# A change to a kernel

A Trainium2 kernel in raw Bass. Each change is traced through the code before it is run; then its result is given, and at the end why.

## The inputs

From the reference program:

~~~python
D_MODEL = 1024
BATCH = 1
SEQ = 256
DEPTH = 2
GRID_W = 64
CTX_LEN = 256
CHUNK = 64
SHORT_CONV = 3
GLA_HEADS = 4
GLA_DK = 128
GLA_DV = 256
GLA_GATE_RANK = 16
GLA_GATE_TAU = 16.0
SSD_HEADS = 16
SSD_HEADDIM = 64
SSD_STATE = 128
SSD_GROUPS = 2
DT_MIN = 0.001
DT_MAX = 0.1
CONF_CH = D_MODEL
CONF_KERNEL = 31
GDN_HEADS = 8
GDN_DK = 128
GDN_DV = 128
N_EXPERTS = 16
EC_CAPACITY = 2
EXPERT_FF = D_MODEL
GLA_QK = GLA_HEADS * GLA_DK
GLA_V = GLA_HEADS * GLA_DV
SSD_INNER = SSD_HEADS * SSD_HEADDIM
SSD_BC = SSD_GROUPS * SSD_STATE
GDN_QK = GDN_HEADS * GDN_DK
GDN_V = GDN_HEADS * GDN_DV
AB_SPLITS = (GLA_QK, GLA_QK, GLA_V, GLA_V, 2 * GLA_GATE_RANK, SSD_INNER, SSD_INNER, SSD_BC, SSD_BC, 2 * SSD_HEADS)
IN_AB = 2 * GLA_QK + 2 * GLA_V + 2 * GLA_GATE_RANK + 2 * SSD_INNER + 2 * SSD_BC + 2 * SSD_HEADS
AB_MIX = GLA_V + SSD_INNER
CD_SPLITS = (CONF_CH, CONF_CH, GDN_QK, GDN_QK, GDN_V, GDN_V, 2 * GDN_HEADS, 2 * GDN_HEADS)
CD_MIX = CONF_CH + GDN_V
~~~

The reference program's inputs, by name, type and shape:

~~~text
x: float32 [1, 256, 1024]
c: float32 [1, 1024]
ctx: float32 [1, 256, 1024]
c_ctx: float32 [1024]
mod_w: float32 [2, 1024, 6144]
mod_b: float32 [2, 6144]
norm1_g: float32 [2, 1024]
norm2_g: float32 [2, 1024]
ab_w_in: float32 [1, 1024, 5696]
ab_b_in: float32 [1, 5696]
ab_w_out: float32 [1, 2048, 1024]
ab_b_out: float32 [1, 1024]
gla_w_gate2: float32 [1, 2, 16, 512]
gla_b_gate2: float32 [1, 2, 512]
gla_norm_g: float32 [1, 1024]
ssd_conv_w: float32 [1, 3, 1536]
ssd_conv_b: float32 [1, 1536]
ssd_dt_bias: float32 [1, 2, 16]
ssd_a_log: float32 [1, 2, 16]
ssd_d: float32 [1, 16]
ssd_norm_g: float32 [1, 1024]
cd_w_in: float32 [1, 1024, 6176]
cd_b_in: float32 [1, 6176]
cd_w_out: float32 [1, 2048, 1024]
cd_b_out: float32 [1, 1024]
conf_dw_w: float32 [1, 31, 1024]
conf_dw_b: float32 [1, 1024]
conf_ln_g: float32 [1, 1024]
conf_ln_b: float32 [1, 1024]
gdn_conv_w: float32 [1, 3, 3072]
gdn_a_log: float32 [1, 2, 8]
gdn_dt_bias: float32 [1, 2, 8]
gdn_norm_g: float32 [1, 1024]
moe_router: float32 [2, 1024, 16]
moe_w1: float32 [2, 16, 1024, 1024]
moe_w3: float32 [2, 16, 1024, 1024]
moe_w2: float32 [2, 16, 1024, 1024]
final_norm_g: float32 [1024]
~~~

## The kernel

This version passes the check below. Parts that the changes do not touch are left out, as marked.

~~~python
from contextlib import ExitStack
import concourse.bass as bass
from concourse import mybir
ALU = mybir.AluOpType
ACT = mybir.ActivationFunctionType
F32 = mybir.dt.float32
I32 = mybir.dt.int32
BF16 = mybir.dt.bfloat16
AX = mybir.AxisListType
P = 128
D = 1024
KD = D // P
SEQ = 256
T = 2 * SEQ
NT = T // P
# ... lines 16 to 22 left out
E, CAP = 16, 32
# ... lines 24 to 43 left out
CD_HALVES = {9: (1, 0), 18: (1, 1), 28: (2, 0), 32: (2, 1)}
# ... lines 45 to 70 left out
    def mod(layer, r):
        return [(f"mod{layer}{r}", i, 1) for i in range(2)]
# ... lines 73 to 80 left out
    halves = mod(1, 1) + mod(1, 2)
# ... lines 82 to 86 left out
NORM_ACT = 6
# ... lines 88 to 91 left out
        self.groups = weight_groups()
# ... lines 93 to 100 left out
def hybrid_backbone(nc, A, out):
    rg = Ring()
    assert tuple(rg.place[rg.first[f"moe{layer}"]] % RING for layer in range(2)) == MOE_SLOT
    with ExitStack() as ctx:
        def sem(name):
            return ctx.enter_context(nc.semaphore(name))
        def sb(name, shape, dt=F32, stack=ctx):
            return stack.enter_context(nc.sbuf_tensor(name, shape, dt))
        bank01 = ctx.enter_context(nc.psum_tensor("bank01", [P, 2, 512], F32))
        bank23 = ctx.enter_context(nc.psum_tensor("bank23", [P, 2, 512], F32))
        ps = [bank01[:, 0, :], bank01[:, 1, :], bank23[:, 0, :], bank23[:, 1, :]] \
# ... lines 112 to 114 left out
        hT = sb("hT", [P, KD, T])
        cols = sb("cols", [P, NCOLS])
        modT = sb("modT", [P, 2, 12, 4, 2])
        afac = sb("afac", [P, 2, 2, KD, 2])
        ident = sb("ident", [P, P])
        ones = sb("ones", [P, P])
        m_far = sb("m_far", [P, 2, P], BF16)
        identb = sb("identb", [P, P], BF16)
        rst64 = sb("rst64", [P, T])
        rst128 = sb("rst128", [P, T])
        small = sb("small", [P, T])
        rstd = sb("rstd", [P, T])
        iota1 = sb("iota1", [P, CAP])
        gbias = sb("gbias", [P, KD, 2])
        act_c = sb("act_c", [P, KD, 32])
# ... lines 130 to 135 stand in the diff
            return modT[:, layer, 2 * part + k // 4, k % 4, s:s + 1]
        with ExitStack() as st:
# ... lines 138 to 160 left out
            with ExitStack() as s2:
# ... lines 162 to 168 left out
                s_in = sb("s_in", [P, 3, T], F32, s2)
                row1 = sb("row1", [P, T], F32, s2)
# ... lines 171 to 176 stand in the diff
                dskI = hT[:, 0:4, :].rearrange("p a (b c) -> p (a b) c", c=P)
                wv = [mrow[:, :], rstd[:, :]]
# ... lines 179 to 181 left out
        with ExitStack() as st:
            xgs = sb("xgs", [P, 2, 2, KD, P], F32, st)
            htok = sb("htok", [P, NT, D], F32, st)
# ... lines 185 to 189 left out
            router = rst64[:, 0:KD * 32].rearrange("p (k e) -> p k e", e=32)
            aff = sb("aff", [P, NT, E], F32, st)
            affc = sb("affc", [P, 2, 48], F32, st)
# ... lines 193 to 195 left out
            lgT = pgate[:, 0, 0, 0:P]
# ... lines 197 to 199 left out
            xg = [[xgs[:, b, s, :, :] for s in range(2)] for b in range(2)]
            yex = [pgate[:, s, :, :].rearrange("p a b -> p (a b)") for s in range(2)]
            sil = [small[:, :], mrow[:, :]]
        with ExitStack() as st:
# ... lines 204 to 215 left out
            pmask = sb("pmask", [P, 5, 64], F32, st)
# ... lines 217 to 222 stand in the diff
            cacc2 = wk[:, 3:5, :]
            gsig = [rstd[:, 256 * i:256 * i + 256] for i in range(2)]
# ... lines 225 to 251 left out
        w_used = sem("w_used")
# ... lines 253 to 257 left out
        S = {}
        def sg(name):
            if name not in S:
                S[name] = sem(name)
            return S[name]
# ... lines 263 to 268 left out
        def ring_quarters(layer, gi, q, n=1):
            at = ring_place(layer, gi, q) % (4 * RING)
            return ring[:, :, :, :].rearrange("p a b n -> p (a b) n")[:, at:at + n, :].rearrange("p b n -> p (b n)")
        def load_experts(sp, first, layer):
# ... lines 273 to 281 left out
            def free(gi, q):
                g, k = order[order.index((gi, q)) - 4 * RING]
                if k == 3:
                    sp.wait_ge(w_used, first + g + 1)
                else:
                    sp.wait_ge(sg("quarter_used"), 36 * Q * layer + 3 * g + k + 1)
            if layer == 0:
                sp.wait_ge(sg("ssd_y"), 8)
                sp.dma_start(early[:, :], part(last, 0, 4096)).then_inc(early_in, 16)
                sp.wait_ge(sg("prod_done"), out_product(2, 7))
                half_of(0, 0)
                sp.wait_ge(w_used, first - RING + 1)
                half_of(0, 2)
# ... lines 295 to 301 stand in the diff
                whole(0)
# ... lines 303 to 308 left out
                sp.dma_start(hT[:, :, 0:SEQ], part(RING, 0, 2048).rearrange("p (k t) -> p k t", t=SEQ)).then_inc(spare_in, 16)
# ... lines 310 to 313 left out
                sp.wait_ge(w_used, first + 2 - RING + 1)
                half_of(2, 2)
                sp.wait_ge(sg("x_ready"), 3)
# ... lines 317 to 323 stand in the diff
            for gi in range(RING, 12 * Q):
# ... lines 325 to 366 left out
        PLAN = {"gla": plan("gla", AB_GLA, GLA_KINDS, "ab_b", 0), "ssd": plan("ssd", AB_SSD, SSD_KINDS, "ab_b", len(AB_GLA)),
                "cd": plan("cd", CD_ALL, CD_KINDS, "cd_b", 0)}
        PAIRS = [PLAN["gla"][j:j + 2] for j in range(1, 17, 2)] + [PLAN["ssd"][j:j + 2] for j in range(0, 20, 2)]
# ... lines 370 to 386 left out
        def mixed(u, n):
            return (0 if u < GLA_PAIRS else 12) + 4 * u + n
# ... lines 389 to 392 left out
        def out_product(v, n):
            return 7 * len(PAIRS) + OUT_ORDER.index((v, n)) + 1
# ... lines 395 to 398 left out
        def out_part(v, n):
            if n in (1, 5):
                return (small if n == 1 else sqb)[:, SEQ * (v % 2):SEQ * (v % 2) + SEQ]
# ... lines 402 to 408 stand in the diff
        mixed_out = {1: [bmc[:, i, SEQ * j:SEQ * j + SEQ] for i in range(2) for j in range(2)]
# ... lines 410 to 415 left out
        def out_weights(c):
            return slot(rg.first["about"] + c // 4)[:, c % 4, :].rearrange("p (k c) -> p k c", k=16)
# ... lines 418 to 445 left out
        def norm_tokens(cw, g):
            n = cw // 4
# ... lines 448 to 456 stand in the diff
            return 16 * layer + 2 * len(streams) * q + b
        @block.sync
        def _(sp):
# ... lines 460 to 469 left out
            for half in range(2):
                sp.wait_ge(sg("out_ready"), half + 1)
                sp.dma_start(out.rearrange("(k p) t -> p k t", p=P)[:, 4 * half:4 * half + 4, :],
                             hT[:, 4 * half:4 * half + 4, SEQ:T]).then_inc(sg("out_written"), 16)
            sp.wait_ge(sg("out_written"), 32)
        @block.tensor
        def _(pe):
            mm = nc.tensor.matmul
            def group_in(n):
                pe.wait_ge(landed[n % RING], rg.landed[n])
# ... lines 480 to 486 stand in the diff
                    pe.wait_ge(sg("mod_row_copied"), 3 * layer + r)
                for kh in halves:
                    if layer == 0 and r == 0 and kh == 1:
                        keep_warm(14, 0)
                    n = rg.at[f"mod{layer}{r}", kh]
                    group_in(n)
                    w = slot(n).rearrange("p g (k n) -> p g k n", k=4)
                    for k in range(4):
                        for g in range(4):
# ... lines 496 to 510 stand in the diff
                    nc.tensor.transpose(ps[7][:, q * P:(q + 1) * P], mrow[:, q * P:(q + 1) * P], ident[:, :])
                pe.drain().then_inc(sg("mod_turned"), 1)
            def modulation(layer, r):
                modulation_rows(layer, r)
                modulation_turn(layer, r)
            def cd_between(j):
                if j == 24:
                    gdn_gates()
                if j in CD_HALVES:
                    r, kh = CD_HALVES[j]
# ... lines 521 to 525 left out
            def norm(cw):
                for j in range(KD):
                    k = j // 2 + (KD // 2 if j % 2 else 0)
                    pe.wait_ge(sg("norm_squares2" if j % 2 else "norm_squared"), j // 2 + 1)
                    for g in range(4):
                        last = mm(ps[7][32 * g:32 * g + 32, 0:cw // 4], ones[:, 0:32], hT[:, k, norm_tokens(cw, g)],
                                  start=(j == 0), stop=(j == KD - 1), tile_position=(0, 32 * g))
                last.then_inc(sg("norm_sums"), 1)
            def norm_spread(i, cw):
                n = cw // 4
                pe.wait_ge(sg("norm_inverse"), i + 1)
                for g in range(4):
                    last = mm(norm_bank(i)[:, n * g:n * g + n], ident[:, 32 * g:32 * g + 1].broadcast_to([P, P]), rstd[:, 0:n],
                              start=True, stop=True, skip_group_check=True)
                last.then_inc(sg("norm_spread"), 1)
            def norm_sum(i, k, cw):
                pe.wait_ge(sg("norm_squared"), KD // 2 + 8 * (i - 1) + k + 1)
                for g in range(4):
                    last = mm(norm_bank(i)[32 * g:32 * g + 32, 0:cw // 4], ones[:, 0:32], hT[:, k, norm_tokens(cw, g)],
# ... lines 545 to 550 stand in the diff
# ... lines 551 to 555 left out
            def pair(u, hook):
                a, b = PAIRS[u]
                wa, wb = weights(a), weights(b)
# ... lines 559 to 639 left out
                def turns(u, n):
                    if u > GLA_PAIRS and n:
                        p = PAIRS[u - 1][n - 1]
                        if p["turn"] is not None:
                            turn(p)
# ... lines 645 to 1030 left out
            def out_projection_cd():
# ... lines 1032 to 1056 left out
                for c in range(4):
# ... lines 1058 to 1068 stand in the diff
                                                    5: (1, 1, 0, mixed_out[1], True),
# ... lines 1070 to 1106 left out
                    last.then_inc(sg("prod_done"), 1)
                for v, n in OUT_ORDER:
                    product(v, n)
                    if (v, n) == (0, 1):
                        pe.wait_ge(sg("ssd_squares"), 8)
# ... lines 1112 to 1162 stand in the diff
                    if q >= Q or b >= 2 * len(streams):
# ... lines 1164 to 1169 stand in the diff
                        pe.wait_ge(sg("moe_added"), 8 * (Q * layer + q - 1))
# ... lines 1171 to 1241 left out
                def turn_gates(u):
                    if u >= 2 * len(streams):
                        return
                    s, half = streams[u // 2], u % 2
# ... lines 1246 to 1248 left out
                    for r in range(2):
                        for tt in range(2):
                            last = nc.tensor.transpose(ps[5 + half][:, 256 * r + P * tt:256 * r + P * tt + P],
                                                       pgate[:, s, tt, (2 * half + r) * P:(2 * half + r + 1) * P], ident[:, :])
                    last.then_inc(sg("gates_turned"), 1)
# ... lines 1254 to 1262 stand in the diff
                    if n:
# ... lines 1264 to 1271 left out
                    pe.wait_ge(sg("moe_xg"), gathered(layer, streams, q + 1, 0))
# ... lines 1273 to 1325 left out
            ssd_gates()
# ... lines 1327 to 1334 stand in the diff
            keep_warm(3, 5)
            project(PLAN["cd"], ready=2, between=cd_between)
            pe.wait_ge(sg("turn_copied"), counts["turn"])
# ... lines 1338 to 1344 stand in the diff
        @block.scalar
        def _(act):
# ... lines 1347 to 1349 left out
            def modulation(layer, r):
                act.wait_ge(sg("mod_rows"), 3 * layer + r + 1)
                if 3 * layer + r:
                    act.wait_ge(sg("mod_turned"), 3 * layer + r)
                act.drain()
                A_(mrow[:, :], ps[6][:, :], ACT.Copy).then_inc(sg("mod_row_copied"), 1)
            def norm(i, layer, which, cw):
                if i == 0:
                    act.wait_ge(consts_in, 48)
                    for k in range(KD // 2):
# ... lines 1360 to 1374 stand in the diff
                        cc = slice(s * SEQ, (s + 1) * SEQ)
                        last = A_(hT[:, k, cc], hT[:, k, cc], ACT.Identity, bias=mod(layer, 3 * which, k, s),
                                  scale=afac[:, layer, which, k, s:s + 1])
                    last.then_inc(sg("h_ready"), 1)
# ... lines 1379 to 1620 left out
            def out_projection_ab():
                for v, n in COPIES:
# ... lines 1623 to 1625 left out
                    A_(out_part(v, n), out_banks(v)[{1: 0, 5: 1, 6: 0, 4: 3}[n]], ACT.Copy).then_inc(sg("out_copied"), 1)
            def out_projection(layer, streams):
                act.wait_ge(sg("out_bias"), 1)
                for c in range(8):
# ... lines 1630 to 1632 left out
                    for s in streams:
# ... lines 1634 to 1656 stand in the diff
# ... lines 1657 to 1666 left out
                def result(q, hd):
                    act.wait_ge(w_used, used(layer, q, 10 + hd))
                    if layer + q:
                        act.wait_ge(sg("moe_sum"), 8 * (Q * layer + q))
                    for s in streams:
# ... lines 1672 to 1677 stand in the diff
# ... lines 1678 to 1781 left out
            act.dma_start(vbias[:, :, :].rearrange("p e c -> p (e c)"), A["gla_bv"].broadcast_to([P, 8 * P])).then_inc(consts_in, 16)
# ... lines 1783 to 1785 left out
            act.dma_start(router[:, :, :], A["router"][0]).then_inc(sg("router_in"), 16)
# ... lines 1787 to 1790 left out
# ... lines 1791 to 1799 stand in the diff
            project(PLAN["cd"], dest, lambda p: 0.0, between=gate_softplus)
            act.wait_ge(sg("glu_done"), KD)
            act.dma_start(router[:, :, :], A["router"][1]).then_inc(sg("router_in"), 16)
# ... lines 1803 to 1810 stand in the diff
        def _(dve):
            V = nc.vector
            def modulation(layer, r):
                dve.wait_ge(sg("mod_turned"), 3 * layer + r + 1)
                src = ps[7][:, :].rearrange("p (q g s) -> p g q s", q=4, g=4)[:, :, :, 0:2]
                bias = col(f"mod_b{layer}", 16 * r, 16).rearrange("p (g q) -> p g q", g=4).unsqueeze(3).broadcast_to([P, 4, 4, 2])
                V.tensor_tensor(modT[:, layer, 4 * r:4 * r + 4, :, :], src, bias, ALU.add)
                dve.drain().then_inc(sg("mod_added"), 1)
                if r != 1:
                    w = r // 2
                    sc = modT[:, layer, 6 * w + 2:6 * w + 4, :, :].rearrange("p a b s -> p (a b) s")
                    g = col("norm1" if w == 0 else "norm2", 8 * layer, 8).unsqueeze(2).broadcast_to([P, KD, 2])
                    V.scalar_tensor_tensor(afac[:, layer, w, :, :], sc, 1.0, g, ALU.add, ALU.mult).then_inc(sg("afac_ready"), 1)
            def squares(cw):
                for k in range(KD // 2, KD):
                    xk = x[:, k, T - cw:T]
                    V.tensor_tensor(hT[:, k, T - cw:T], xk, xk, ALU.mult).then_inc(sg("norm_squares2"), 1)
            def inverse_root(i, cw):
                n = cw // 4
                dve.wait_ge(sg("norm_sums"), i + 1)
# ... lines 1831 to 1837 stand in the diff
                    squares(cw)
                inverse_root(i, cw)
                for k in range(KD):
                    V.tensor_tensor(hT[:, k, c0:T], x[:, k, c0:T], norm_bank(i)[:, 0:cw], ALU.mult).then_inc(sg("norm_scaled"), 1)
                if i == 0:
                    return
                layer, which = i // 2, i % 2
                dve.wait_ge(sg("afac_ready"), 2 * layer + which + 1)
                dve.drain()
                for k in range(NORM_ACT, KD):
                    for s in range(c0 // SEQ, 2):
                        cc = slice(s * SEQ, (s + 1) * SEQ)
                        last = V.tensor_scalar(hT[:, k, cc], hT[:, k, cc], afac[:, layer, which, k, s:s + 1], mod(layer, 3 * which, k, s), ALU.mult, ALU.add)
                    last.then_inc(sg("h_shifted"), 1)
# ... lines 1852 to 1901 left out
                V.scalar_tensor_tensor(to, pair_banks(u)[bank], p["bias"], src, ALU.add, ALU.add).then_inc(sg("pair_out"), 1)
# ... lines 1903 to 2045 left out
            def gdn():
# ... lines 2047 to 2188 left out
                for g in range(4):
                    og2 = q_t[:, 2 * g:2 * g + 2, :, :]
                    V.tensor_tensor(og2, og2, onr[:, 2 * g:2 * g + 2, :].unsqueeze(3).broadcast_to([P, 2, 2, P]), ALU.mult).then_inc(sg("head_normed"), 1)
# ... lines 2192 to 2197 left out
            def final():
                inverse_root(4, SEQ)
                for k in range(KD):
# ... lines 2201 to 2206 stand in the diff
                lat, ctx_ = slice(SEQ, T), slice(0, SEQ)
                dve.drain()
                dve.wait_ge(sg("weights_mixed"), out_mixed(0, 0))
# ... lines 2210 to 2221 left out
                for v in range(4):
                    for n, (half, s, bank, product, copy) in enumerate(((0, 0, 2, 2, 1), (0, 1, 1, 3, 6), (1, 1, 0, 7, 5), (1, 0, 0, 7, 4))):
                        c, cc = 2 * v + half, slice(SEQ * s, SEQ * s + SEQ)
# ... lines 2225 to 2230 stand in the diff
                        dve.drain()
                        last = V.tensor_tensor(hT[:, c, cc], x[:, c, cc], x[:, c, cc], ALU.mult)
# ... lines 2233 to 2235 left out
            def out_projection(layer, streams, bias):
                for s in streams:
                    for h in range(2):
                        last = V.tensor_tensor(gbias[:, 4 * h:4 * h + 4, s], modT[:, layer, 4 + h, :, s], col(bias, 4 * h, 4), ALU.mult)
                last.then_inc(sg("out_bias"), 1)
# ... lines 2241 to 2246 stand in the diff
                dve.drain().then_inc(sg("x_ready"), 1)
            def route(layer, streams):
                n = 2 * len(streams)
                tl = slice(NT - n, NT)
# ... lines 2251 to 2258 stand in the diff
                V.tensor_reduce(rowst[:, 0, tl], lg, AX.X, ALU.max)
                dve.drain()
                V.tensor_tensor(aff[:, tl, :], lg, over_experts(rowst[:, 0, tl]), ALU.subtract).then_inc(sg("logits_shifted"), 1)
                dve.wait_ge(sg("aff_exp"), layer + 1)
# ... lines 2263 to 2267 left out
                dve.drain()
# ... lines 2269 to 2276 stand in the diff
                bufs = [affT, pickw[:, 0, :], pickw[:, 1, :], pickw[:, 0, :], pickw[:, 1, :]]
# ... lines 2278 to 2287 left out
                dve.drain().then_inc(sg("affinities"), 1)
                dve.wait_ge(sg("aff_turned"), 2 * layer + 2)
                V.tensor_copy(slotT[:, :, :], ps[4][:, 0:96].rearrange("p (a b) -> p a b", a=2))
                dve.drain()
                for e0, ne in ((0, 4), (4, E - 4)):
                    for s in streams:
                        for tt in range(2):
                            pv = pick[:, s, tt, CAP * e0:CAP * (e0 + ne)].rearrange("p (e c) -> p e c", e=ne)
# ... lines 2296 to 2301 stand in the diff
                                        aff[:, 2 * s + tt, :].unsqueeze(2).broadcast_to([P, E, CAP]), ALU.mult)
                dve.drain().then_inc(sg("picks"), 1)
                for i, s in enumerate(streams):
                    for half in range(2):
                        dve.wait_ge(sg("gates_turned"), 4 * layer + 2 * i + half + 1)
                        V.tensor_copy(gateT[:, s, 2 * half:2 * half + 2, :], ps[5 + half][:, :].rearrange("p (q t) -> p q t", q=2)).then_inc(sg("gates_copied"), 1)
                dve.drain().then_inc(sg("routed"), 1)
            def experts(layer, streams):
                def hidden(q, hf):
                    dve.wait_ge(w_used, used(layer, q, 4 * hf + 3))
# ... lines 2312 to 2500 left out
            project_ssd(dest, ssd_taps)
# ... lines 2502 to 2508 stand in the diff
            dve.wait_ge(sg("cd_consts"), 1)
            project(PLAN["cd"], dest, cd_taps, between=gate_softplus)
# ... lines 2511 to 2517 stand in the diff
        @block.gpsimd
        def _(pool):
# ... lines 2520 to 2546 left out
            def mix_weights(u):
                wa, wb = [weights(p) for p in PAIRS[u]]
                a11, a12, a21, a22 = wa[:, 0:4, :], wa[:, 4:8, :], wb[:, 0:4, :], wb[:, 4:8, :]
                pool.wait_ge(sg("prod_done"), 7 * u + 1)
                G.tensor_tensor(a11, a11, a21, ALU.subtract).then_inc(sg("weights_mixed"), 1)
                pool.drain()
                G.tensor_tensor(a21, a21, a22, ALU.add).then_inc(sg("weights_mixed"), 1)
                pool.wait_ge(sg("prod_done"), 7 * u + 3)
                pool.drain()
                G.tensor_tensor(a22, a22, a11, ALU.subtract).then_inc(sg("weights_mixed"), 1)
                pool.drain()
                G.tensor_tensor(a12, a12, a22, ALU.subtract).then_inc(sg("weights_mixed"), 1)
            def mix_h():
# ... lines 2560 to 2562 left out
                for to, a, b in ((t1, [hT[:, k, l] for k in range(4)], [hT[:, k, c] for k in range(4)]),
                                 (t2, [hT[:, 4 + k, l] for k in range(4)], t1), (t4, [hT[:, 4 + k, c] for k in range(4)], t2),
                                 (t3, [hT[:, 4 + k, l] for k in range(4)], [hT[:, k, l] for k in range(4)])):
# ... lines 2566 to 2576 stand in the diff
# ... lines 2577 to 2581 left out
                    elif n == 2:
                        pool.wait_ge(sg("prod_done"), out_product(v, 1))
# ... lines 2584 to 2600 left out
                        G.tensor_tensor(v, v, vbias[:, e, :], ALU.add).then_inc(sg("weights_mixed"), 1)
# ... lines 2602 to 2664 left out
            def gdn():
# ... lines 2666 to 2670 left out
# ... lines 2671 to 2676 stand in the diff
# ... lines 2677 to 2802 left out
    for gi, (name, half, kh) in enumerate(MOE_ORDER):
# ... lines 2804 to 2824 left out
        "router": np.tile(a["moe_router"].reshape(2, KD, P, E).transpose(0, 2, 1, 3), 2),
# ... lines 2826 to 2841 left out
~~~

## The check

Each version is built for the chip and then run in the instruction-level simulator with its race detector on. The run must end, and the outputs must be finite and agree with the reference within bounds. A version can fail by a data race, a semaphore race, a deadlock, NaN or inf, wrong values, a read of memory that it has not written, or a refusal by the build. The simulator fills memory that was never written with NaN and refuses most reads of bytes that still belong to an earlier tile.

## Change 1, to the kernel above

~~~diff
--- before.py
+++ after.py
@@ -130,6 +130,8 @@
         mrow = sb("mrow", [P, 512])
         dsk = sb("dsk", [P, SH])
         table = sb("table", [P, 1])
+        bcol = sb("bcol", [P, 1])
+        rtok = sb("rtok", [P, NT])
         def col(name, i=0, n=1):
             return cols[:, COL_AT[name] + i:COL_AT[name] + i + n]
         def mod(layer, part, k, s):
@@ -171,6 +173,7 @@
                 sqb = sb("sqb", [P, T], F32, s2)
                 dtT, acT, dtw, cdec, eal, albuf, nacT = [sb(f"ssd_g{i}", [P, NT, 64], F32, s2) for i in range(7)]
                 alog_e = sb("alog_e", [P, 1], F32, s2)
+                shift0 = sb("shift0", [P, P], F32, s2)
                 dtc, ac, sp_w, sp_l, sp_z, sp_u = [x[:, i, :] for i in range(6)]
                 cbs = [x[:, 6, :], x[:, 7, :]]
                 mats = [x[:, i, :] for i in (0, 2, 3, 4, 5)] + [row1[:, :], hT[:, 6, :], hT[:, 7, :]]
@@ -217,6 +220,7 @@
             emask = sb("emask", [P, 2, P], F32, st)
             trim = sb("trim", [P, 2, 64], F32, st)
             id64 = sb("id64", [P, 64], F32, st)
+            bdiag = [shift0[:, :], emask[:, 0, :]]
             conf = x[:, :, 0:SEQ]
             wkf = wk[:, :, :].rearrange("p a b -> p (a b)")
             cpad2 = wkf[:, 0:4 * (SEQ + 2)].rearrange("p (a b c) -> p a b c", a=2, b=2)
@@ -295,7 +299,7 @@
                 sp.dma_start(xgs[:, 1, :, :, :].rearrange("p s k c -> p (s k c)"), part(RING, 4096, 2048)).then_inc(spare_in, 16)
                 whole(1)
                 whole(2)
-                sp.wait_ge(sg("htok_turned"), 2 * NT)
+                sp.wait_ge(sg("norm_sums"), 2)
                 sp.dma_start(hT[:, :, :].rearrange("p k t -> p (k t)"), part(RING, 0, 4096)).then_inc(spare_in, 16)
             else:
                 sp.wait_ge(sg("gdn_O"), KD)
@@ -317,7 +321,7 @@
                 sp.dma_start(xgs[:, 1, 0, :, :].rearrange("p k c -> p (k c)"), part(RING, 7168, 1024)).then_inc(spare_in, 16)
                 sp.dma_start(htok[:, 0:2, :].rearrange("p t n -> p (t n)"), part(RING + 1, 0, 2048)).then_inc(spare_in, 16)
                 sp.dma_start(x[:, :, 0:SEQ], part(RING + 1, 2048, 2048).rearrange("p (k t) -> p k t", t=SEQ)).then_inc(spare_in, 16)
-                sp.wait_ge(sg("htok_turned"), 3 * NT)
+                sp.wait_ge(sg("norm_sums"), 4)
                 sp.dma_start(hT[:, :, SEQ:T], part(RING, 2048, 2048).rearrange("p (k t) -> p k t", t=SEQ)).then_inc(spare_in, 16)
                 sp.wait_ge(sg("logits_turned"), 2)
                 sp.dma_start(pgate[:, 0, :, :].rearrange("p a c -> p (a c)"), part(RING + 1, 4096, 1024)).then_inc(spare_in, 16)
@@ -402,7 +406,7 @@
             return nacT[:, :, :].rearrange("p t r -> p (t r)") if n == 4 else mrow[:, 0:SEQ]
         COPIES = [(0, 1), (0, 5), (1, 1), (1, 5)] + [(v, n) for v in range(2) for n in (6, 4)] \
             + [(v, n) for v in (2, 3) for n in (1, 5, 6, 4)]
-        OUT_MIX = [(0, 1), (1, 1), (0, 0), (0, 2), (1, 2), (0, 4), (0, 3), (1, 4), (1, 3), (2, 1), (2, 2), (2, 4), (2, 3),
+        OUT_MIX = [(0, 1), (1, 1), (0, 0), (0, 2), (1, 2), (0, 4), (0, 3), (1, 4), (1, 3), (2, 1), (2, 2), (2, 4), (2, 3), (4, 1), (4, 0),
                    (3, 1), (3, 2), (3, 4), (3, 3)]
         def out_mixed(v, n):
             return mixed(len(PAIRS), 0) + OUT_MIX.index((v, n)) + 1
@@ -448,9 +452,17 @@
             return slice(T - cw + n * g, T - cw + n * g + n)
         def h_wait(eng, i, k):
             if i and k >= NORM_ACT:
-                eng.wait_ge(sg("h_shifted"), (KD - NORM_ACT) * (i - 1) + k - NORM_ACT + 1)
+                eng.wait_ge(sg("h_shifted"), k - NORM_ACT + 1)
             else:
-                eng.wait_ge(sg("h_ready"), (KD + NORM_ACT * (i - 1) if i else 0) + k + 1)
+                eng.wait_ge(sg("h_ready"), (KD if i else 0) + k + 1)
+        def folded(s):
+            return rst64[:, 256 * s:256 * s + 256].rearrange("p (k e) -> p k e", e=32)
+        def router_folded(layer):
+            return mixed(len(PAIRS), 0) + len(OUT_MIX) + 1 if layer else out_mixed(4, 0)
+        def turns(layer):
+            return [(half, t) for half in range(2) for t in range(2 * layer, NT)]
+        def turn_bank(layer, m):
+            return ps[1 + m % 2 + (m >= 6)]
         def out_scaled_at(layer, c):
             return (k_t[:, c % 2, :, :].rearrange("p t c -> p (t c)") if layer else s_in[:, c % 2, :])
         def gathered(layer, streams, q, b):
@@ -480,7 +492,7 @@
             def keep_warm(n, bank):
                 for _ in range(n):
                     mm(ps[bank][:, 0:P], ident[:, :], ident[:, :], start=True, stop=True, skip_group_check=True)
-            def modulation_rows(layer, r, halves=(0, 1)):
+            def modulation_rows(layer, r, halves=(0, 1), between=None):
                 if layer == 0 and r == 0:
                     pe.wait_ge(sg("cond_ready"), 1)
                 else:
@@ -496,15 +508,20 @@
                             last = mm(ps[6][32 * g:32 * g + 32, :], act_c[:, 4 * kh + k, :], w[:, g, k, :],
                                       start=(kh == 0 and k == 0), stop=(kh == 1 and k == 3),
                                       tile_position=(0, 32 * g))
-                        if kh == 0 and r == 0 and k == 1 + 2 * (1 - layer):
+                        if k == 3:
+                            last.then_inc(w_used, 1)
+                        if kh == 0 and r == 0 and layer == 0 and k == 3:
                             norm_spread(layer, T)
-                    last.then_inc(w_used, 1)
+                        if between is not None:
+                            between(kh, k)
                 if halves[-1] == 1:
                     pe.drain().then_inc(sg("mod_rows"), 1)
             def modulation_turn(layer, r):
                 pe.wait_ge(sg("mod_row_copied"), 3 * layer + r + 1)
-                if r == 0:
-                    pe.wait_ge(sg("norm_scaled"), KD * (layer + 1))
+                if r == 0 and layer == 0:
+                    pe.wait_ge(sg("norm_scaled"), KD)
+                elif r == 0:
+                    pe.wait_ge(sg("norm_ms"), 2)
                 if layer or r:
                     pe.wait_ge(sg("mod_added"), 3 * layer + r)
                 for q in range(4):
@@ -545,6 +562,46 @@
                               start=(k == 0), stop=(k == KD - 1), tile_position=(0, 32 * g))
                 if k == KD - 1:
                     last.then_inc(sg("norm_sums"), 1)
+            def logit_shift(layer):
+                pe.wait_ge(sg("router_in"), 16 * (layer + 1))
+                for k in range(KD):
+                    for g in range(4):
+                        mm(ps[4][32 * g:32 * g + 32, 0:2], router[:, k, :], modT[:, layer, 6 + k // 4, k % 4, :],
+                           start=(k == 0), stop=(k == KD - 1), tile_position=(0, 32 * g))
+            def logit(layer, k):
+                if k == 0:
+                    pe.wait_ge(sg("weights_mixed"), router_folded(layer))
+                n = 64 if layer else P
+                for g in range(4):
+                    last = mm(ps[4][32 * g:32 * g + 32, 0:n], folded(1 if layer else g // 2)[:, k, :],
+                              x[:, k, norm_tokens(SEQ if layer else T, g)], start=(k == 0), stop=(k == KD - 1), tile_position=(0, 32 * g))
+                if k == KD - 1:
+                    last.then_inc(sg("logits"), 1)
+            def turn_logits(layer):
+                def groups(v, h):
+                    return v.rearrange("p (t h r) -> p t h r", h=2, r=32)[:, :, h, :]
+                def halves(bank, left, right, start, stop):
+                    for h in range(2):
+                        last = mm(bank[64 * h:64 * h + 64, 64:128].rearrange("p (t r) -> p t r", r=32), left, groups(right, h),
+                                  start=start, stop=stop, skip_group_check=True, tile_position=(0, 64 * h))
+                    return last
+                if layer:
+                    halves(ps[3], ones[:, 0:64], bdiag[1], True, False)
+                    pe.wait_ge(sg("logits_copied"), 2)
+                    halves(ps[3], lgT[:, 0:64], ident, False, True).then_inc(sg("logits_turned"), 1)
+                    halves(ps[0], rstd[:, 0:64], ident, True, True)
+                else:
+                    mm(ps[3][:, 0:P], ones[:, :], bdiag[0], start=True, stop=False)
+                    pe.wait_ge(sg("logits_copied"), 1)
+                    mm(ps[3][:, 0:P], lgT, ident[:, :], start=False, stop=True).then_inc(sg("logits_turned"), 1)
+                    mm(ps[0][:, 0:P], rstd[:, 0:P], ident[:, :], start=True, stop=True)
+            def turn_tokens(layer, m):
+                half, t = turns(layer)[m]
+                if m >= 2:
+                    pe.wait_ge(sg("htok_copied"), 8 * layer + m - 1)
+                for k in range(4):
+                    last = nc.tensor.transpose(turn_bank(layer, m)[:, k * P:(k + 1) * P], x[:, 4 * half + k, t * P:(t + 1) * P], ident[:, :])
+                last.then_inc(sg("htok_turned"), 1)
             def gla_gate(n):
                 h, d = n // 2, n % 2
                 if n == 0:
@@ -1058,11 +1115,16 @@
                     chunk(c, 8)
                 for c in range(4, 8):
                     chunk(c, 0)
+                    if c == 4:
+                        logit_shift(1)
                     if c == 7:
                         for k in range(7):
                             norm_sum(3, k, SEQ)
+                        for k in range(7):
+                            logit(1, k)
                     chunk(c, 8)
                 norm_sum(3, 7, SEQ)
+                logit(1, 7)
             def out_projection_ab():
                 def product(v, n):
                     bank, half, k0, right, start = {1: (0, 0, 0, [mixA[:, k, 0:SEQ] for k in range(8)], True),
@@ -1112,51 +1174,46 @@
                         mm(ps[4], ones[:, :], squared[3], start=False, stop=True).then_inc(sg("ssd_sums"), 1)
                     if n == 7 and v % 2:
                         pe.drain().then_inc(w_used, 1)
+                    if (v, n) == (1, 7):
+                        logit_shift(0)
                     if (v, n) == (3, 4):
                         for k in range(6):
                             norm_sum(1, k, T)
+                        for k in range(6):
+                            logit(0, k)
                 for k in (6, 7):
                     norm_sum(1, k, T)
-            def route(layer, streams):
-                tiles = [t for t in range(NT) if t // 2 in streams]
-                def turn_tokens(i, t):
-                    for half in range(2):
-                        m = 2 * i + half + 8 * layer
-                        if i >= 1:
-                            pe.wait_ge(sg("htok_copied"), m - 1)
-                        for k in range(4):
-                            last = nc.tensor.transpose(ps[1 + half][:, k * P:(k + 1) * P],
-                                                       hT[:, 4 * half + k, t * P:(t + 1) * P], ident[:, :])
-                        last.then_inc(sg("htok_turned"), 1)
+                    logit(0, k)
+            def route(layer):
+                def turn_affinities():
+                    pe.wait_ge(sg("affinities"), 2 * layer + 1)
+                    for tt in range(2):
+                        last = nc.tensor.transpose(ps[3][0:48, tt * P:(tt + 1) * P], affc[:, tt, :], ident[:, :])
+                    last.then_inc(sg("aff_turned"), 1)
+                def between(kh, k):
+                    if (kh, k) == (0, 1):
+                        turn_logits(0)
+                    if (kh, k) == (0, 3):
+                        turn_affinities()
                 if layer:
                     keep_warm(7, 5)
-                    norm_spread(3, SEQ)
-                    keep_warm(3, 5)
-                pe.wait_ge(sg("router_in"), 16 * (layer + 1))
-                for k in range(KD):
-                    h_wait(pe, 2 * layer + 1, k)
-                    for t in tiles:
-                        last = mm(ps[0][32 * t:32 * t + 32, 0:P], router[:, k, :], hT[:, k, t * P:t * P + P],
-                                  start=(k == 0), stop=(k == KD - 1), tile_position=(0, 32 * t))
-                last.then_inc(sg("logits"), 1)
-                turn_tokens(0, tiles[0])
-                pe.wait_ge(sg("logits_copied"), layer + 1)
-                nc.tensor.transpose(ps[3][:, 0:P], lgT, ident[:, :]).then_inc(sg("logits_turned"), 1)
-                if layer == 0:
-                    modulation_turn(1, 0)
-                for i, t in enumerate(tiles):
-                    if i:
-                        turn_tokens(i, t)
-                keep_warm(6 if layer else 2, 5)
-                pe.wait_ge(sg("affinities"), 2 * layer + 1)
-                for tt in range(2):
-                    last = nc.tensor.transpose(ps[3][0:48, tt * P:(tt + 1) * P], affc[:, tt, :], ident[:, :])
-                last.then_inc(sg("aff_turned"), 1)
-                keep_warm(26, 5)
+                    turn_logits(1)
+                    keep_warm(8, 5)
+                    turn_affinities()
+                else:
+                    modulation_rows(1, 0, between=between)
+                for m in range(4):
+                    turn_tokens(layer, m)
+                if layer:
+                    keep_warm(14, 5)
                 pe.wait_ge(sg("affinities"), 2 * layer + 2)
                 for tt in range(2):
                     last = nc.tensor.transpose(ps[4][:, 48 * tt:48 * tt + 48], pickw[:, 1, tt * P:(tt + 1) * P], ident[0:48, 0:48])
                 last.then_inc(sg("aff_turned"), 1)
+                if layer == 0:
+                    modulation_turn(1, 0)
+                    turn_tokens(0, 4)
+                    turn_tokens(0, 5)
             def experts(layer, streams):
                 first = rg.first[f"moe{layer}"]
                 def gather(q, b):
@@ -1164,6 +1221,10 @@
                         return
                     half, s = b // len(streams), streams[b % len(streams)]
                     no = gathered(layer, streams, q, b)
+                    if q == 0 and b in (0, ns):
+                        pe.wait_ge(sg("htok_copied"), 8 * layer + 2 * ns * (half + 1))
+                    if q + layer == 0 and b == 1:
+                        pe.wait_ge(sg("mod_added"), 4)
                     if b >= 2:
                         pe.wait_ge(sg("moe_xg"), no - 1)
                     elif q > 0:
@@ -1254,9 +1315,11 @@
                 ns = len(streams)
                 keep_warm(2 if layer else 3, 5)
                 pe.wait_ge(sg("picks"), 3 * layer + 1)
-                pe.wait_ge(sg("htok_copied"), 8 * layer + 4 * ns)
                 for b in range(ns):
                     gather(0, b)
+                if layer == 0:
+                    turn_tokens(0, 6)
+                    turn_tokens(0, 7)
                 for q in range(Q):
                     n = 2 * (Q * layer + q)
                     pe.wait_ge(sg("moe_xg"), gathered(layer, streams, q, ns))
@@ -1327,8 +1390,7 @@
             modulation(0, 2)
             ssd()
             out_projection_ab()
-            modulation_rows(1, 0)
-            route(0, (0, 1))
+            route(0)
             experts(0, (0, 1))
             keep_warm(8, 5)
             norm_spread(2, T)
@@ -1338,7 +1400,7 @@
             pe.wait_ge(sg("proj_evacuated"), counts["tile"])
             gdn()
             out_projection_cd()
-            route(1, (1,))
+            route(1)
             experts(1, (1,))
             keep_warm(5, 5)
             norm_spread(4, SEQ)
@@ -1360,15 +1422,13 @@
                         A_(hT[:, k, T - cw:T], x[:, k, T - cw:T], ACT.Square).then_inc(sg("norm_squared"), 1)
                 act.wait_ge(sg("norm_ms"), i + 1)
                 A_(rstd[:, 0:cw // 4], rstd[:, 0:cw // 4], ACT.Sqrt).then_inc(sg("norm_root"), 1)
-                if i in (1, 3):
-                    A_(table[:, :], ones[:, 0:1], ACT.Exp)
                 if i == 0:
                     modulation(0, 0)
                 if layer is None:
                     return
                 act.wait_ge(sg("afac_ready"), 2 * layer + which + 1)
                 for k in range(NORM_ACT if i else KD):
-                    act.wait_ge(sg("norm_scaled"), 8 * i + k + 1)
+                    act.wait_ge(sg("norm_scaled"), 4 * i + k + 1)
                     for s in range(2):
                         if s == 0 and cw < T:
                             continue
@@ -1634,23 +1694,35 @@
                         cc = slice(s * SEQ, (s + 1) * SEQ)
                         last = A_(out_scaled_at(layer, c)[:, cc], ps[c % 4][:, cc], ACT.Identity, bias=gbias[:, c, s:s + 1], scale=mod(layer, 2, c, s))
                     last.then_inc(sg("out_copied"), 1)
-            def route(layer, streams):
-                n = 2 * len(streams)
-                for m in range(2 * n):
-                    t = (NT - n) + m // 2
-                    act.wait_ge(sg("htok_turned"), 8 * layer + m + 1)
-                    A_(htok[:, t, 512 * (m % 2):512 * (m % 2) + 512], ps[1 + m % 2][:, :], ACT.Copy).then_inc(sg("htok_copied"), 1)
-                    if m == 1:
-                        act.wait_ge(sg("logits_shifted"), layer + 1)
-                        A_(aff[:, NT - n:NT, :], aff[:, NT - n:NT, :], ACT.Exp).then_inc(sg("aff_exp"), 1)
+            def token_copy(layer, m):
+                half, t = turns(layer)[m]
+                act.wait_ge(sg("htok_turned"), 8 * layer + m + 1)
+                if m == 0:
+                    A_(rtok[:, :], (ps[0][:, 64:192] if layer == 0 else ps[0][:, 0:128]).rearrange("p (t r) -> p t r", r=32)[:, :, 0], ACT.Copy)
+                    act.drain()
+                A_(htok[:, t, 512 * half:512 * half + 512], turn_bank(layer, m)[:, :], ACT.Identity, scale=rtok[:, t:t + 1]).then_inc(sg("htok_copied"), 1)
+            def route(layer):
+                cw = SEQ if layer else T
+                act.wait_ge(sg("norm_ms"), 2 * layer + 2)
+                A_(rstd[:, 0:cw // 4], rstd[:, 0:cw // 4], ACT.Sqrt).then_inc(sg("norm_root"), 1)
+                A_(table[:, :], ones[:, 0:1], ACT.Exp)
+                act.wait_ge(sg("logits_shifted"), layer + 1)
+                A_(aff[:, 2 * layer:NT, :], aff[:, 2 * layer:NT, :], ACT.Exp).then_inc(sg("aff_exp"), 1)
+                if layer == 0:
+                    modulation(1, 0)
+                for m in range(4 if layer else 6):
+                    token_copy(layer, m)
+                act.wait_ge(sg("afac_ready"), 2 * layer + 2)
             def experts(layer, streams):
                 def gather(q, b):
                     if q >= Q or b >= 2 * len(streams):
                         return
                     half, s = b // len(streams), streams[b % len(streams)]
                     act.wait_ge(sg("gathered"), gathered(layer, streams, q, b) + 1)
-                    A_(xg[q % 2][s][:, 4 * half:4 * half + 4, :], ps[(4, 7)[b % 2]].rearrange("p (k c) -> p k c", k=4),
-                       ACT.Copy).then_inc(sg("moe_xg"), 1)
+                    for k in range(4 * half, 4 * half + 4):
+                        last = A_(xg[q % 2][s][:, k, :], ps[(4, 7)[b % 2]][:, (k % 4) * P:(k % 4) * P + P], ACT.Identity,
+                                  bias=mod(layer, 3, k, s), scale=afac[:, layer, 1, k, s:s + 1])
+                    last.then_inc(sg("moe_xg"), 1)
                 def gate(q, hf):
                     n = 2 * (Q * layer + q) + hf
                     act.wait_ge(w_used, used(layer, q, 4 * hf + 1))
@@ -1672,6 +1744,9 @@
                         last = A_(yex[s][:, 512 * hd:512 * hd + 512], ps[(5 if hd == 0 else 2) + s], ACT.Copy)
                     last.then_inc(sg("moe_ycopied"), 1)
                 for b in range(4):
+                    if layer == 0 and b == 2:
+                        token_copy(0, 6)
+                        token_copy(0, 7)
                     gather(0, b)
                 for q in range(Q):
                     gate(q, 0)
@@ -1791,9 +1866,7 @@
             act.wait_ge(sg("head_mixed"), GH + 2)
             act.dma_start(x[:, :, :], A["xT"].rearrange("(k p) t -> p k t", p=P)).then_inc(sg("x_again"), 16)
             out_projection_ab()
-            norm(1, 0, 1, T)
-            modulation(1, 0)
-            route(0, (0, 1))
+            route(0)
             experts(0, (0, 1))
             norm(2, 1, 0, T)
             act.wait_ge(sg("cd_consts"), 1)
@@ -1803,8 +1876,7 @@
             act.wait_ge(sg("conf_ready"), 1)
             gdn()
             out_projection(1, (1,))
-            norm(3, 1, 1, SEQ)
-            route(1, (1,))
+            route(1)
             experts(1, (1,))
             norm(4, None, None, SEQ)
         @block.vector
@@ -1831,7 +1903,8 @@
                 V.tensor_scalar(rstd[:, 0:n], norm_bank(i)[:, 0:n], 1.0 / D, 1e-6, ALU.mult, ALU.add).then_inc(sg("norm_ms"), 1)
                 dve.wait_ge(sg("norm_root"), i + 1)
                 V.reciprocal(rstd[:, 0:n], rstd[:, 0:n]).then_inc(sg("norm_inverse"), 1)
-                dve.wait_ge(sg("norm_spread"), i + 1)
+                if i % 2 == 0:
+                    dve.wait_ge(sg("norm_spread"), i // 2 + 1)
             def norm(i, cw):
                 c0 = T - cw
                 if i == 0:
@@ -2201,6 +2274,12 @@
                     V.scalar_tensor_tensor(hT[:, k, SEQ:T], x[:, k, SEQ:T], col("final", k), norm_bank(4)[:, 0:SEQ], ALU.mult, ALU.mult)
                     if k % 4 == 3:
                         dve.drain().then_inc(sg("out_ready"), 1)
+            def router_shift(layer):
+                for r in (slice(0, 64), slice(64, 128)):
+                    s = 1 if layer or r.start else 0
+                    V.tensor_copy(bcol[r, :], ps[4][r, s:s + 1])
+                dve.drain()
+                V.tensor_scalar(bdiag[layer], ident[:, :], bcol[:, 0:1], None, ALU.mult)
             def out_projection_ab():
                 def mix(to, a, b):
                     return V.tensor_tensor(to, a, b, ALU.subtract)
@@ -2225,6 +2304,8 @@
                         y = s_in[:, n // 2, SEQ * (n % 2):SEQ * (n % 2) + SEQ]
                         dve.wait_ge(sg("prod_done"), out_product(v, product))
                         dve.wait_ge(sg("out_copied"), COPIES.index((v, copy)) + 1)
+                        if (v, n) == (2, 0):
+                            router_shift(0)
                         V.scalar_tensor_tensor(y, out_banks(v)[bank], col("ab_bout", c), out_part(v, copy), ALU.add, ALU.add).then_inc(sg("pair_out"), 1)
                         dve.drain()
                         V.scalar_tensor_tensor(x[:, c, cc], y, mod(0, 2, c, s), x[:, c, cc], ALU.mult, ALU.add)
@@ -2241,6 +2322,8 @@
                 for c in range(8):
                     dve.wait_ge(sg("out_copied"), len(COPIES) + c + 1)
                     cc = slice(0 if 0 in streams else SEQ, T)
+                    if c == 4:
+                        router_shift(1)
                     last = V.tensor_tensor(x[:, c, cc], x[:, c, cc], out_scaled_at(layer, c)[:, cc], ALU.add).then_inc(sg("out_added"), 1)
                     dve.drain()
                     V.tensor_tensor(hT[:, c, cc], x[:, c, cc], x[:, c, cc], ALU.mult).then_inc(sg("norm_squared"), 1)
@@ -2251,8 +2334,10 @@
                 def over_experts(v):
                     return v.unsqueeze(2).broadcast_to([P, n, E])
                 V.memset(affc[:, :, :], 0.0)
+                inverse_root(2 * layer + 1, 256 * len(streams))
+                dve.drain()
                 dve.wait_ge(sg("logits"), layer + 1)
-                V.tensor_copy(lgT, ps[0][:, 0:P])
+                V.tensor_tensor(lgT[:, 0:64 * len(streams)], ps[4][:, 0:64 * len(streams)], rstd[:, 0:64 * len(streams)], ALU.mult)
                 dve.drain().then_inc(sg("logits_copied"), 1)
                 dve.wait_ge(sg("logits_turned"), layer + 1)
                 lg = ps[3][:, 0:P].rearrange("p (t r) -> p t r", t=NT)[:, tl, 0:E]
@@ -2269,8 +2354,6 @@
                 for s in streams:
                     V.tensor_copy(affc[:, :, 32 * s:32 * s + E], aff[:, 2 * s:2 * s + 2, :])
                 dve.drain().then_inc(sg("affinities"), 1)
-                if layer == 0:
-                    modulation(1, 0)
                 dve.wait_ge(sg("aff_turned"), 2 * layer + 1)
                 V.tensor_copy(affT, ps[3][0:48, 0:SEQ])
                 dve.drain()
@@ -2296,6 +2379,8 @@
                             V.tensor_tensor(pv, slotT[:, tt, 32 * s + e0:32 * s + e0 + ne].unsqueeze(2).broadcast_to([P, ne, CAP]),
                                             iota1[:, :].unsqueeze(1).broadcast_to([P, ne, CAP]), ALU.is_equal)
                     dve.drain().then_inc(sg("picks"), 1)
+                    if layer + e0 == 0:
+                        modulation(1, 0)
                 for s in streams:
                     for tt in range(2):
                         V.tensor_tensor(pgate[:, s, tt, :].rearrange("p (e c) -> p e c", e=E), pick[:, s, tt, :].rearrange("p (e c) -> p e c", e=E),
@@ -2502,7 +2587,6 @@
             ssd_gates()
             ssd()
             out_projection_ab()
-            norm(1, T)
             route(0, (0, 1))
             experts(0, (0, 1))
             norm(2, T)
@@ -2511,7 +2595,6 @@
             dve.drain()
             gdn()
             out_projection(1, (1,), "cd_bout")
-            norm(3, SEQ)
             route(1, (1,))
             experts(1, (1,))
             final()
@@ -2566,11 +2649,19 @@
                     for k in range(4):
                         last = G.tensor_tensor(to[k], a[k], b[k], ALU.subtract)
                     pool.drain().then_inc(sg("weights_mixed"), 1)
+            def fold_router(layer, s):
+                pool.wait_ge(sg("router_in"), 16 * (layer + 1))
+                pool.wait_ge(sg("afac_ready"), 2 * layer + 2)
+                return G.tensor_tensor(folded(s), router[:, :, :], afac[:, layer, 1, :, s].unsqueeze(2).broadcast_to([P, KD, 32]), ALU.mult)
             def mix_out():
                 for v, n in OUT_MIX:
-                    wa, wb = out_weights(2 * v), out_weights(2 * v + 1)
-                    a11, a12, a21, a22 = wa[:, 0:8, :], wa[:, 8:16, :], wb[:, 0:8, :], wb[:, 8:16, :]
-                    if n == 0:
+                    if v < 4:
+                        wa, wb = out_weights(2 * v), out_weights(2 * v + 1)
+                        a11, a12, a21, a22 = wa[:, 0:8, :], wa[:, 8:16, :], wb[:, 0:8, :], wb[:, 8:16, :]
+                    if v == 4:
+                        pool.wait_ge(sg("prod_done"), out_product(2, 1))
+                        last = fold_router(0, n)
+                    elif n == 0:
                         pool.wait_ge(sg("ssd_y"), 8)
                         pool.wait_ge(sg("ssd_gated"), 8)
                         for i, to in enumerate((bmc, cmc)):
@@ -2671,6 +2762,7 @@
                 pool.wait_ge(sg("gate_gap"), 2)
                 pool.wait_ge(sg("gate_exps"), 2)
                 pool.wait_ge(w_used, rg.at["cd", 48] + 1)
+                fold_router(1, 1).then_inc(sg("weights_mixed"), 1)
                 G.memset(Yt[0:64, 1, :, 64:128], 0.0)
                 pool.drain()
                 G.memset(Yt[64:128, 0, :, 0:64], 0.0)
~~~

### Trace

1. The hunks in order.
 - New SBUF `bcol`, `rtok [P, NT]`; `shift0` in `s2`; `bdiag = [shift0, emask[:, 0, :]]`.
 - Two SP loads into `hT` now wait `norm_sums` 2 and 4 instead of `htok_turned`.
 - `OUT_MIX` gains (4,1), (4,0). `h_wait` is recounted. New helpers `folded`, `router_folded`, `turns`, `turn_bank`.
 - PE: `modulation_rows` gets `between`; `modulation_turn` gets new waits; `logit_shift`, `logit` (ps[4]), `turn_logits` (ps[3], ps[0]) and `turn_tokens` (ps[1..3], from `x`) are added; both out projections, `route` and `gather` change.
 - ACT: norms 1 and 3 shrink into `route`; `token_copy` scales by `rtok`; `gather` applies scale and shift.
 - DVE: `norm_spread` count, `router_shift`, `lgT` scaled by `rstd`, `modulation(1, 0)` moved.
 - Pool: `fold_router`.

2. Norm counters. PE spreads now run only for i = 0, 2, 4. DVE waits `i // 2 + 1` for even i, so 1, 2, 3. `norm_scaled` gets 8 from i=0 and 8 from i=2; ACT waits `4 * i + k + 1`, which is 9 at i=2, k=0. `h_ready` is 8 then 6 more; `KD + k + 1` = 9..14. `h_shifted` comes from i=2 only, so `k - NORM_ACT + 1` = 1, 2. `norm_ms` and `norm_root` still rise for every i, because DVE's `route` calls `inverse_root(2 * layer + 1, ...)` and ACT's `route` does the Sqrt after `norm_ms` 2 and 4. The counts agree.

3. The `w_used` move. `if k == 3: last.then_inc(w_used, 1)` marks the same final matmul of each half as before. For layer 0, r 0, kh 0 the spread still follows k=3. No difference.

4. Router folding. `folded(0)` is `rst64[:, 0:256]`, the very bytes of `router`. Does folding s=0 destroy the source of s=1? `OUT_MIX` lists (4,1) before (4,0), so s=1 is produced first. Both are elementwise over the same partitions, so each Q7 core rereads only its own. `logit_shift(0)` also reads `router`; Pool waits `prod_done` for (2,1), and the shift is issued after (1,7). `OUT_ORDER` is not printed in full, so that order is taken only as far as v ascending suggests. `logit` waits `router_folded(0) = out_mixed(4, 0)`. For layer 1, `fold_router` writes `folded(1)` from the reloaded router, after `router_in` 32 and `afac_ready` 4.

5. ps[4] between shift and logits. `router_shift(0)` reads columns 0 and 1 on DVE at (2,0), before the c=4 squares. PE issues `norm_sum(1, k)` for k up to 5 before `logit(0, 0)`, and k=5 needs the square of c=5, later in DVE's queue and drained. The read therefore precedes the overwrite. In layer 1 the read is at c == 4; `logit(1, 0)` follows `norm_sum(3, 6)`, needing c=6. Ordered too.

6. `bdiag` and the logits. out[p, j] = sum over q of ones · diag(bcol)[q, j] = bcol[j], and the second matmul adds lgT transposed, so each logit row gets its shift. PE reads `bdiag[0]` before waiting `logits_copied`, but `norm_sum(1, 7)` already waited for squares later than `router_shift`. Layer 0: partitions 32g + e, token tile g, so ps[3] column 32g + e. Layer 1: `halves` sends groups (t, h) to rows 64h and columns 64 + 32t; DVE reads tiles 2:4, columns 64 and up. Correct. Whether `shift0` shares bytes with an early `xgs` load cannot be told from the lines printed.

7. Who writes what `rtok` reads? PE layer 0: `mm(ps[0][:, 0:P], rstd[:, 0:P], ident[:, :], ...)`. Row p, column j is rstd[j, p]; group g sits in partitions 32g..32g+31, so column 32g holds the inverse root of token 128g + p. The four wanted columns are 0, 32, 64, 96. PE layer 1 writes columns 64:128, with tiles t = 2, 3 at columns 64 and 96.
 ACT reads `(ps[0][:, 64:192] if layer == 0 else ps[0][:, 0:128])` as (t r), r = 0. Layer 1: t = 2, 3 land on columns 64 and 96, right. Layer 0: t = 0, 1, 2, 3 land on columns 64, 96, 128, 160.

8. Does anything shift the layer 0 columns by 64? The matmul's output is `[:, 0:P]` with ident unshifted, and `scale=rtok[:, t:t + 1]` uses t = 0..3 straight from `turns(0)`. So tile 0 is scaled with tile 2's inverse root and tile 1 with tile 3's. Tiles 2 and 3 take columns 128 and 160, which this matmul does not write. Those were filled earlier by out projection products: product 1 has bank 0 with a right side of `mixA[:, k, 0:SEQ]`, 256 columns. They are written, finite numbers with no relation to a root. The suspicion stands: layer 0's `htok` is wrong on every schedule.

9. Does the damage reach the output? Gather multiplies `htok` by the picks; ACT then forms `xg` with afac scale and mod bias; the experts use that, and their result goes into `x` for layer 1. Routing itself uses `lgT`, which DVE scales by `rstd` directly, and stays right. Expert inputs of half the tokens carry arbitrary factors, far beyond rounding.

10. Token banks. `turn_bank` gives m = 0..7: 1, 2, 1, 2, 1, 2, 2, 3. m=6 writes ps[2], which m=5 used, and its own wait is `htok_copied` 5, meaning m=4 copied. The m=5 copy is the sixth increment. Between them PE waits `picks` 1, `htok_copied` 4 and `mod_added` 4, none from ACT after the m=5 copy. So the printed lines leave a possible PE write against ACT read in ps[2], which per the Trainium skill's PSUM page is a collision if simultaneous. In time, the m=5 copy comes far earlier: the pick comparisons on DVE and two gathers lie between. The rest of `gather` is left out, so a closing wait there cannot be excluded.

11. Deadlock. PE `turn_logits(0)` needs `logits_copied` 1, which needs ACT's Sqrt, first in its `route`. `turn_affinities` needs ACT's Exp, before ACT's `modulation(1, 0)`. ACT then needs `mod_rows` 4, from PE with no ACT wait in between. `mod_added` 4 follows `modulation_turn(1, 0)` and DVE's picks. ACT copies m=6, 7 before gather b=2, whose PE side waits 8. No cycle.

12. The `hT` loads at `norm_sums` 2 and 4: the squares have been summed by then, and tokens are turned from `x`. The removed waits on `htok_turned` have no reader left.

13. Weighing. The column window for layer 0's `rtok` is certain and finite, and shows at the comparison. The ps[2] reuse would show sooner, but depends on a copy lagging a long stretch of work, or on a wait not printed. The forecast is that the run ends with finite outputs beyond the bounds.

Verdict before the run: it gives wrong values (chance of passing: 3 in 100).

### Result

The version failed with a data race.

~~~text
PsumBankConflict: PSUM bank conflict (core 0): PE WRITE(bank23) and the earlier Activation READ(bank23) both use PSUM bank 2, partitions 0-31, and nothing orders them: the earlier instruction is Activation instruction #400 and engine PE is only synchronized with Activation instructions through #399.
Prior Instruction I-9965 : ACT Activation wait:S[htok_turned]>=6 out=[dt.float32@htok_set+1536:[[4096, 128], [1, 512]]] in=[dt.float32@bank23_set:[[1024, 128], [1, 512]], 0, dt.float32@rtok_set+1:[[4, 128], [1, 1]], 0] func=ActivationFunctionType.Identity  update:S[htok_copied]++1
Current Instruction I-2798 :  PE Matmult wait:S[htok_copied]>=5 out=[dt.float32@bank23_set:[[1024, 128], [1, 128]]] in=[dt.float32@ident_set:[[128, 128], [1, 128]], dt.float32@x_set+2304:[[4096, 128], [1, 128]]] start_tensor_calc=True stop_tensor_calc=True is_transpose=True tile_size=(128, 128) tile_position=(0, 0) 
~~~

## Trying a fix

Step 10 found it: Activation #400 is the m=5 copy out of bank 2, `htok_copied` 6, while the PE write for m=6 waits only for 5. That wait must count 6. Steps 7 and 8 found a second fault, mended too: layer 0's `rtok` must read columns 0:128.

~~~diff
--- before.py
+++ after.py
@@ -599,5 +599,5 @@
                 half, t = turns(layer)[m]
                 if m >= 2:
-                    pe.wait_ge(sg("htok_copied"), 8 * layer + m - 1)
+                    pe.wait_ge(sg("htok_copied"), 8 * layer + m - 1 + (m == 6))
                 for k in range(4):
                     last = nc.tensor.transpose(turn_bank(layer, m)[:, k * P:(k + 1) * P], x[:, 4 * half + k, t * P:(t + 1) * P], ident[:, :])
@@ -1699,5 +1699,5 @@
                 act.wait_ge(sg("htok_turned"), 8 * layer + m + 1)
                 if m == 0:
-                    A_(rtok[:, :], (ps[0][:, 64:192] if layer == 0 else ps[0][:, 0:128]).rearrange("p (t r) -> p t r", r=32)[:, :, 0], ACT.Copy)
+                    A_(rtok[:, :], ps[0][:, 0:128].rearrange("p (t r) -> p t r", r=32)[:, :, 0], ACT.Copy)
                     act.drain()
                 A_(htok[:, t, 512 * half:512 * half + 512], turn_bank(layer, m)[:, :], ACT.Identity, scale=rtok[:, t:t + 1]).then_inc(sg("htok_copied"), 1)
~~~

The m=6 turn now follows the sixth `htok_copied`, whose ACT copy stands in `route` and needs nothing from later PE work, so no cycle arises. The m=7 turn goes to `ps[3]`, which DVE has finished reading. Layer 0's roots sit at columns 0, 32, 64 and 96, layer 1's at 64 and 96. No increment or space changes. The remaining risk is a later race in the experts or in layer 1 that the early stop hid. Chance of passing: 85 in 100.

The patched version passed the check.

The run confirms that no detected race remains and the outputs are within bounds, on the simulator only; the patched version was not run on a chip. The m=6 wait cures the bank reuse. It gives up only the overlap of the m=6 transposes with the m=5 copy. Both hunks ran together, so neither is proven alone. Giving m=6 another bank in `turn_bank` would be another place, if one is free.

## Why change 1 failed

A wait that covers the copy two turns back protects a bank only while the previous turn used another bank, as when the banks alternate. Before the change they did: `ps[1 + half]` with a wait of `m - 1`. The Trainium skill's PSUM page gives the rule for a chip: a TensorE write and a ScalarE read on one bank and quadrant at once raise `PSUM_COLLISION`, and nothing stalls them. How often they would overlap was not run.

The second fault has its own rule: a reader must take the columns that the matmul wrote, which for layer 0 are those of `ps[0][:, 0:P]`.

The trace in hindsight. Step 10 had the pair and both counts, then set it aside: "In time, the m=5 copy comes far earlier", and step 13 said it "depends on a copy lagging". That took elapsed time for order. The check asks whether something orders the accesses, and the waits listed there already showed that nothing printed does. Ranking the certain wrong value above it was the error, since the race detector stops at the earlier event.

The second fault, steps 7 and 8, holds on the code, but its effect was not run by itself: the race came first, and the patched version mends both. Step 8's claim that columns 128 and 160 hold product 1's results rests on `out_banks`, whose body is not printed.

To carry over. When a rotation over PSUM banks changes its pattern partway, list for each index the previous user of its bank and check that a wait, there or earlier in the queue, covers that user's access. An unordered pair is a race for the detector however long the work between them.
